# A change to a kernel

A Trainium2 kernel in Tile. Each change is traced through the code before it is run; then its result is given, and at the end why.

## The inputs

From the reference program:

~~~python
D_MODEL = 1024
BATCH = 1
SEQ = 2048
DEPTH = 1
HEAD_DIM = 64
FOX_HEADS = 8
DIFF_HEADS = 4
FOX_WIDTH = FOX_HEADS * HEAD_DIM
DIFF_WIDTH = DIFF_HEADS * 2 * HEAD_DIM
MIX_WIDTH = FOX_WIDTH + DIFF_WIDTH
IN_WIDTH = 3 * FOX_WIDTH + FOX_HEADS + 3 * DIFF_WIDTH
D_FF = ((8 * D_MODEL // 3 + 255) // 256) * 256
BLOCK_Q = 128
EPS = 1e-6
kernel_name = "fox_diffattn_hybrid_adaln"
_drawn_inputs = setup_inputs
def setup_inputs(seed: int = 0) -> dict:
    key = jax.random.key(seed)
    ks = jax.random.split(key, 20)
    f32 = jnp.float32
    nrm = lambda k, shape, s: jax.random.normal(k, shape, f32) * s
    d = D_MODEL
    return {
        "x": nrm(ks[0], (BATCH, SEQ, d), 1.0),
        "c": nrm(ks[1], (BATCH, d), 1.0),
        "ln1_g": 1.0 + nrm(ks[2], (DEPTH, d), 0.02),
        "ln2_g": 1.0 + nrm(ks[3], (DEPTH, d), 0.02),
        "w_ada": nrm(ks[4], (DEPTH, d, 6 * d), 0.5 * d ** -0.5),
        "b_ada": nrm(ks[5], (DEPTH, 6 * d), 0.02),
        "w_in": nrm(ks[6], (DEPTH, d, IN_WIDTH), d ** -0.5),
        "b_f": 1.5 + nrm(ks[7], (DEPTH, FOX_HEADS), 0.1),
        "fox_qk_g": 1.0 + nrm(ks[8], (DEPTH, 2, HEAD_DIM), 0.02),
        "diff_qk_g": 1.0 + nrm(ks[9], (DEPTH, 2, HEAD_DIM), 0.02),
        "diff_lam": nrm(ks[10], (DEPTH, 4, HEAD_DIM), 0.1),
        "diff_norm_g": 1.0 + nrm(ks[11], (DEPTH, 2 * HEAD_DIM), 0.02),
        "w_out": nrm(ks[12], (DEPTH, MIX_WIDTH, d), MIX_WIDTH ** -0.5),
        "w_gate": nrm(ks[13], (DEPTH, d, D_FF), d ** -0.5),
        "w_up": nrm(ks[14], (DEPTH, d, D_FF), d ** -0.5),
        "w_down": nrm(ks[15], (DEPTH, D_FF, d), D_FF ** -0.5),
    }
def setup_inputs(seed=0):
    import zlib
    import numpy as np
    out = dict(_drawn_inputs(seed))
    spreads = {}
    factors = {'ln1_g': 8.0,
     'ln2_g': 8.0,
     'b_f': 8.0,
     'fox_qk_g': 8.0,
     'diff_qk_g': 8.0,
     'diff_lam': 3.723,
     'diff_norm_g': 26.131}
    for name, (base, spread) in spreads.items():
        noise = np.random.default_rng([zlib.crc32(name.encode()), seed]).standard_normal(out[name].shape)
        drawn = base * np.exp(spread * noise) if base else spread * noise
        out[name] = __import__('jax').numpy.asarray(drawn.astype(out[name].dtype))
    for name, factor in factors.items():
        out[name] = (out[name] * factor).astype(out[name].dtype)
    return out
~~~

## The kernel

This version passes the check below. Parts that the changes do not touch are left out, as marked.

~~~python
import math
import concourse.bass as bass
import concourse.tile as tile
from concourse import mybir
from concourse.bass_isa import ReduceOp
from concourse.masks import make_identity
from concourse._compat import with_exitstack
F32 = mybir.dt.float32
F16 = mybir.dt.float16
BF16 = mybir.dt.bfloat16
I32 = mybir.dt.int32
AF = mybir.ActivationFunctionType
ALU = mybir.AluOpType
AX = mybir.AxisListType
P = 128
S = 2048
D = 1024
NB = S // P
KT = D // P
HD = 64
DFF = 2816
NFF = DFF // P
CH = 2
NCHUNK = NFF // CH
QC = 512
NQ = S // QC
EPS = 1e-6
OUTSPLIT = (3, 6, 11)
OTAGS = ("ip", "mx")
PVLAG = 3
MXLEAD = 4
TAIL = 20
INBEG = 25
UPG = 80
SHARE = 0.8
FIRST = 2
EARLY = (5,)
FTAGS = ("mx", "st")
PTAGS = ("ip", "pv", "pv")
XFIRST = (0,)
QORDER = (0, 1, 2, 3)
HILO = ("AG",)
GUARD = 2.0**-17
EXPMASK = 0x7F800000
PSHIFT = 5.0 * math.log(2.0)
NEG = -1.0e30
LAM0 = 0.8 - 0.6 * math.exp(-0.3 * 0)
AUGC = (2.0**10, 2.0**-1, 2.0**-12)
GROUPS = [("diff", i) for i in range(4)] + [("fox", i) for i in range(4)]
@with_exitstack
def trunk(ctx, tc, t):
    nc = tc.nc
    const = ctx.enter_context(tc.tile_pool(name="const", bufs=1))
    big = ctx.enter_context(tc.tile_pool(name="big", bufs=1))
    tiny = ctx.enter_context(tc.tile_pool(name="tiny", bufs=1))
    ps = ctx.enter_context(tc.tile_pool(name="ps", bufs=1, space=bass.MemoryType.PSUM))
    dram = ctx.enter_context(tc.tile_pool(name="dram", bufs=1, space=bass.MemoryType.DRAM))
    V, A, G, T = nc.vector, nc.scalar, nc.gpsimd, nc.tensor
    PSB = {"ip": 1, "st": 2, "pv": 2, "mx": 3}
    def bank(tag, dt=F32):
        n = 512 if dt == F32 else 1024
        return ps.tile([P, n], dt, tag=tag, bufs=PSB[tag], name=f"ps_{tag}")
    def small(n, tag, bufs=3, dt=F32):
        return tiny.tile([P, n], dt, tag=tag, bufs=bufs, name=f"t_{tag}")
    cells = const.tile([P, 128], F32, tag="cells", name="cells")
    ncell = [0]
    def cell(n):
        ncell[0] += n
        return cells[:, ncell[0] - n : ncell[0]]
    def keep(n, name, dt=F32):
        return const.tile([P, n], dt, tag=name, name=name)
    A.preload_act_table_set("natural_log_exp_and_others") if hasattr(A, "preload_act_table_set") else None
    idf = const.tile([P, P], F32, tag="idf", name="idf")
    make_identity(nc, idf)
    idh = const.tile([P, P], F16, tag="idh", name="idh")
    V.tensor_copy(idh, idf)
    ones = const.tile([P, 1], F32, tag="ones", name="ones")
    V.memset(ones, 1.0)
    idb = const.tile([P, P], BF16, tag="idb", name="idb")
    V.tensor_copy(idb, idf)
    masks = const.tile([P, QC + P], BF16, tag="masks", name="masks")
    maskq, maskk = masks[:, 0:QC], masks[:, QC:]
    def rowmax(am):
        g = small(1, "cm", bufs=4)
        G.partition_all_reduce(g, am, channels=P, reduce_op=ReduceOp.max)
        return g
    def spread(g):
        return g
    def colmax(am):
        return spread(rowmax(am))
    def pow2(src, s, inv, factor=1.0, up=13):
        tmp = small(1, "p2a")
        V.tensor_scalar(out=tmp, in0=src, scalar1=factor, scalar2=GUARD, op0=ALU.mult, op1=ALU.max)
        e = small(1, "p2b", dt=I32)
        V.tensor_scalar(out=e, in0=tmp.bitcast(I32), scalar1=EXPMASK, scalar2=None, op0=ALU.bitwise_and)
        x = small(1, "p2c", dt=I32)
        V.tensor_scalar(out=x, in0=e, scalar1=EXPMASK, scalar2=None, op0=ALU.bitwise_xor)
        V.tensor_scalar(out=s, in0=x.bitcast(F32), scalar1=2.0**up, scalar2=None, op0=ALU.mult)
        V.tensor_scalar(out=inv, in0=e.bitcast(F32), scalar1=2.0 ** -(up + 1), scalar2=None, op0=ALU.mult)
    def absmax(src):
        am = small(1, "am")
        V.tensor_reduce(out=am, in_=src, op=ALU.max, axis=AX.X, apply_absolute_value=True)
        return am
    def rsqrt(v, out, n):
        l = small(n, f"rl{n}")
        A.activation(l, v, AF.Ln, bias=0.0, scale=1.0)
        y = small(n, f"ry{n}")
        A.activation(y, l, AF.Exp, bias=0.0, scale=-0.5)
        q = small(n, f"rq{n}")
        V.tensor_tensor(out=q, in0=y, in1=y, op=ALU.mult)
        V.tensor_tensor(out=q, in0=q, in1=v, op=ALU.mult)
        V.tensor_scalar(out=q, in0=q, scalar1=-0.5, scalar2=1.5, op0=ALU.mult, op1=ALU.add)
        V.tensor_tensor(out=out, in0=y, in1=q, op=ALU.mult)
    def cast_scaled(eng, out, in_, s):
        if eng == "A":
            A.activation(out, in_, AF.Copy, bias=0.0, scale=s)
        else:
            G.tensor_scalar(out=out, in0=in_, scalar1=s, scalar2=0.0, op0=ALU.mult, op1=ALU.add)
    def sub_scaled(out, in_, s, hi):
        V.scalar_tensor_tensor(out=out, in0=in_, scalar=s, in1=hi, op0=ALU.mult, op1=ALU.subtract)
# ... lines 121 to 126 left out
    V.tensor_scalar(out=ce, in0=ce, scalar1=1.0, scalar2=None, op0=ALU.add)
    V.reciprocal(out=ce, in_=ce)
    V.tensor_tensor(out=cond, in0=ct, in1=ce, op=ALU.mult)
    w1 = ctx.enter_context(tc.tile_pool(name="w1", bufs=1))
    def stage():
        return w1.tile([P, 1024], F32, tag="S", bufs=3, name="stg")
    def mtile():
        return big.tile([P, 4096], F32, tag="M", bufs=4, name="mt")
    def htile():
        return big.tile([P, 4096], F32, tag="H", bufs=4, name="ht")
    xcs = []
    def load_x(c, blocks=range(4)):
        if len(xcs) == c:
            xcs.append((mtile if c else htile)().rearrange("p (b n) -> p b n", b=4))
        for j in blocks:
            r0 = (4 * c + j) * P
            nc.sync.dma_start(xcs[c][:, j, :], t["x"][r0 : r0 + P, :])
    def modulation_scale(ab):
        am = cell(2)
        V.tensor_reduce(out=am, in_=ab.rearrange("p (a k) -> p a k", a=2), op=ALU.max, axis=AX.X, apply_absolute_value=True)
        hb = cell(1)
        V.tensor_tensor(out=hb, in0=am[:, 0:1], in1=am[:, 1:2], op=ALU.add)
        V.tensor_copy(hb, colmax(hb))
        s = cell(1)
        inv = cell(1)
        pow2(hb, s, inv, factor=33.0)
        V.tensor_scalar(out=ab, in0=ab, scalar1=s, scalar2=None, op0=ALU.mult)
        return hb, inv
    def ada_step(acc, m, k):
        if k == 0:
            V.tensor_scalar(out=acc, in0=m, scalar1=cond[:, 0:1], scalar2=None, op0=ALU.mult)
        else:
            V.scalar_tensor_tensor(out=acc, in0=m, scalar=cond[:, k : k + 1], in1=acc, op0=ALU.mult, op1=ALU.add)
    def ada_columns(acc, q, ab):
        b = bank("ip")
        for i in range(KT):
            T.matmul(b[:, i : i + 1], lhsT=acc[:, i * P : (i + 1) * P], rhs=ones[:, 0:1], start=(i == 0), stop=True, skip_group_check=True)
        bb = bada[:, q * KT : (q + 1) * KT]
        if q % 3 == 0:
            V.tensor_tensor(out=ab[:, KT:], in0=b[:, 0:KT], in1=bb, op=ALU.add)
        else:
            V.tensor_tensor(out=ab[:, 0:KT], in0=b[:, 0:KT], in1=bb, op=ALU.add)
            g = lng[:, (q // 3) * KT : (q // 3 + 1) * KT]
            V.scalar_tensor_tensor(out=ab[:, 0:KT], in0=ab[:, 0:KT], scalar=1.0, in1=g, op0=ALU.add, op1=ALU.mult)
    ab1 = cell(2 * KT)
    uh = w1.tile([P, 4, 512], F32, tag="UH", bufs=1, name="uh")
    turn = {"u": 0, "h": 0}
    os_ = w1.tile([P, 2, 512], F32, tag="O", bufs=1, name="os")
    oo, sqs = os_[:, 0].rearrange("p (j n) -> p j n", j=4), os_[:, 1]
    def next_u():
        turn["u"] ^= 1
        return uh[:, turn["u"], :]
    def next_hl():
        turn["h"] ^= 1
        return uh[:, 2 + turn["h"], :].bitcast(F16)
    def norm_rows(xt, y):
        ss = small(1, "nss")
        sq = sqs.bitcast(F16)
        A.activation(sq, xt, AF.Square, bias=0.0, scale=1.0, accum_out=ss)
        v = small(1, "nv")
        V.tensor_scalar(out=v, in0=ss, scalar1=1.0 / D, scalar2=EPS, op0=ALU.mult, op1=ALU.add)
        r = small(1, "nr")
        rsqrt(v, r, 1)
        G.tensor_scalar(out=y, in0=xt, scalar1=r, scalar2=0.0, op0=ALU.mult, op1=ALU.add)
# ... lines 191 to 204 left out
        G.tensor_scalar(out=h[:, :, 0, col : col + P], in0=t3, scalar1=1.0, scalar2=0.0, op0=ALU.mult, op1=ALU.add)
        V.tensor_tensor(out=h[:, :, 1, col : col + P], in0=t3, in1=h[:, :, 0, col : col + P], op=ALU.subtract)
# ... lines 207 to 219 left out
        V.tensor_scalar(out=dng, in0=rv[:, 256:384], scalar1=1.0 - LAM0, scalar2=None, op0=ALU.mult)
        V.tensor_reduce(out=dmax, in_=dng, op=ALU.max, axis=AX.X, apply_absolute_value=True)
# ... lines 222 to 224 left out
        V.tensor_tensor(out=lp, in0=lv4[:, :, 0, :], in1=lv4[:, :, 1, :], op=ALU.mult)
        l2 = cell(2)
        V.tensor_reduce(out=l2, in_=lp, op=ALU.add, axis=AX.X)
        A.activation(l2, l2, AF.Exp, bias=0.0, scale=1.0)
        V.scalar_tensor_tensor(out=nlam, in0=l2[:, 1:2], scalar=-LAM0, in1=l2[:, 0:1], op0=ALU.add, op1=ALU.subtract)
    mixed = dram.tile([S, D], F32, tag="mixed", name="mixed")
    grow = dram.tile([4, D], F32, tag="grow", name="grow")
    cumd = dram.tile([P, 6 * P], F16, tag="cumd", name="cumd")
    hts = []
    def first_norm(blk):
        xt = xcs[blk // 4][:, blk % 4, :]
        norm_rows(xt, xt)
    def first_hT(blk):
        t32 = uh[:, 2 * blk : 2 * blk + 2, :].rearrange("p a n -> p (a n)") if blk < 2 else stage()
        to_hT(xcs[blk // 4][:, blk % 4, :], ab1, hts[blk // 4], (blk % 4) * P, t32, FTAGS[blk % len(FTAGS)] if blk < 4 * FIRST + 4 else "mx")
    vbound = cell(1)
    fgl = keep(NB * 8, "fgl")
    def stage_w(g, res):
        pieces = [("q", 0, P), ("k", P, P), ("v", 2 * P, P)] + ([("f", 3 * P, 8)] if g == 0 else [])
        st, am, sc = {}, {}, {}
        def source(j):
            return t["w_in"][g * 3 + j] if j < 3 else t["w_fg"]
        def fetch(j):
            st[j] = (stage() if j < 3 else os_[:, 0])[:, 0 : KT * pieces[j][2]]
            nc.sync.dma_start(st[j], source(j))
        def bound(j):
            if "info" not in res:
                res["info"] = {"inv": small(4, "winv", bufs=2)}
            am[j] = colmax(absmax(st[j]))
            sc[j] = small(1, "ws", bufs=6)
            if pieces[j][0] == "v":
                res["info"]["gm"] = am[j]
            pow2(am[j], sc[j], res["info"]["inv"][:, j : j + 1])
        def fetch_half():
            a, b = stage(), stage()
            for j in range(3):
                st[j] = (a, a, b)[j][:, (j % 2) * 512 : (j % 2) * 512 + 512]
                nc.sync.dma_start(st[j], source(j)[:, 512:1024])
        def split(j, h):
            nm, c0, n = pieces[j]
            w4 = whalf(g, h)
            st3 = st[j].rearrange("p (k n) -> p k n", n=n)
            if st3.shape[1] == KT:
                st3 = st3[:, 4 * h : 4 * h + 4, :]
            cast_scaled("G" if g else "A", w4[:, :, 0, c0 : c0 + n], st3, sc[j])
            sub_scaled(w4[:, :, 1, c0 : c0 + n], st3, sc[j], w4[:, :, 0, c0 : c0 + n])
        steps = [[], [(0, fetch_half)]]
        for j in range(len(pieces)):
            steps[0] += [(0, lambda j=j: fetch(j)), (1, lambda j=j: bound(j)), (1, lambda j=j: split(j, 0))]
            if g == 0:
                steps[0].append((1, lambda j=j: split(j, 1)))
            else:
                steps[1].append((1, lambda j=j: split(j, 1)))
        if g:
            steps[0].append((0, lambda: stage_w_scales(g, res["info"])))
        return steps
    wbuf = w1.tile([P, 3, 4 * 2 * 392], F16, tag="W", bufs=1, name="wbuf")
    def whalf(g, h):
        return wbuf[:, (2 * g + h) % 3].rearrange("p (k s n) -> p k s n", k=4, s=2)
# ... lines 284 to 288 left out
        V.tensor_scalar(out=vb, in0=info["gm"], scalar1=hb1, scalar2=1050.0, op0=ALU.mult, op1=ALU.mult)
        info["vb"] = vb
        d2 = small(2, "d2", bufs=2)
        V.tensor_scalar(out=d2, in0=ws2[:, 0:2], scalar1=hinv1, scalar2=None, op0=ALU.mult)
        V.reciprocal(out=d2, in_=d2)
        V.tensor_tensor(out=d2, in0=d2, in1=d2, op=ALU.mult)
        eps8 = small(8, "eps8", bufs=2)
        V.tensor_scalar(out=eps8.rearrange("p (a b) -> p a b", a=2), in0=d2.unsqueeze(2).broadcast_to([P, 2, 4]), scalar1=EPS, scalar2=None, op0=ALU.mult)
# ... lines 297 to 302 left out
        V.tensor_scalar(out=dv, in0=sv, scalar1=ws2[:, 2:3], scalar2=hinv1, op0=ALU.mult, op1=ALU.mult)
# ... lines 304 to 313 left out
    vts = w1.tile([P, 2, NB, 260], F16, tag="V", bufs=1, name="vts")
    def group_tiles(g):
        kind, i = GROUPS[g]
        maps = []
        for m in range(2):
            mt = mtile().bitcast(F16).rearrange("p (c n) -> p c n", c=4)
            maps.append(mt)
            QA, K2 = mt[:, 2, :], mt[:, 3, :]
            if kind == "diff":
# ... lines 323 to 334 left out
    def xx(mt):
        return mt[:, 0:2].rearrange("p c n -> p (c n)").rearrange("p (b a n) -> p b a n", b=NB, a=2)
    def vviews(kind, vt):
        if kind == "fox":
            v4 = vt.rearrange("p b (h n) -> p b h n", h=2)
            return v4, HD
        return vt.rearrange("p b (h n) -> p b h n", h=1), 2 * HD
    def inproj_pair(g, res, b0):
        kind, i = GROUPS[g]
        N = 392 if g == 0 else 384
        st = {}
        def project(b):
            if b == 0:
                st["u"] = next_u().rearrange("p (a b n) -> p a b n", a=2, b=2)
                st["v"] = w1.tile([P, 2, P], F32, tag="v32", bufs=1, name="v32")
# ... lines 350 to 355 left out
            for k in range(KT):
                for n, (hs, ws) in enumerate(((0, 0), (0, 1), (1, 0))):
                    T.matmul(pt[:, 0:N], lhsT=h4[:, k, hs, c : c + P], rhs=w4[k // 4][:, k % 4, ws, 0:N], start=(k == 0 and n == 0), stop=(k == KT - 1 and n == 2))
            A.activation(st["u"][:, :, b, :], pt[:, 0 : 2 * P].rearrange("p (a n) -> p a n", a=2), AF.Copy, bias=0.0, scale=1.0)
            A.activation(st["v"][:, b, :], pt[:, 2 * P : 3 * P], AF.Copy, bias=0.0, scale=info["dv"])
            if g == 0:
                V.scalar_tensor_tensor(out=fgl[:, blk * 8 : blk * 8 + 8], in0=pt[:, 384:392], scalar=info["df"], in1=bfr, op0=ALU.mult, op1=ALU.add)
        def split():
# ... lines 364 to 386 left out
            H = 2 * HD // W
# ... lines 388 to 393 left out
        def turn():
            maps, hl = res["maps"], st["hl"]
            for m in range(2):
                nc.sync.dma_start(xx(maps[m])[:, b0 : b0 + 2].rearrange("p b a n -> p (b a) n"), hl[:, m], transpose=True)
            if b0 % 4 == 2:
                c0 = (b0 - 2) * P
                for m in range(2):
                    x4 = xx(maps[m])[:, b0 - 2 : b0 + 2]
                    nc.sync.dma_start(maps[m][0:HD, 2, c0 : c0 + QC].rearrange("p (b n) -> p b n", b=4), x4[0:HD, :, 0])
                    nc.sync.dma_start(maps[m][0:HD, 3, c0 : c0 + QC].rearrange("p (b n) -> p b n", b=4), x4[HD:P, :, 1])
        return [(1, lambda: project(0)), (1, lambda: project(1)), (0.2, split)], (0.1, turn)
    def decay():
        scr = stage()
        def tile_(name):
            i = "aez".index(name)
            return scr[:, i * P : (i + 1) * P]
        x = fgl
        a = tile_("a")
        V.scalar_tensor_tensor(out=a, in0=x, scalar=-1.0, in1=x, op0=ALU.mult, op1=ALU.max)
        e = tile_("e")
        A.activation(e, a, AF.Exp, bias=0.0, scale=-1.0)
        V.tensor_scalar(out=a, in0=e, scalar1=2.0, scalar2=None, op0=ALU.add)
        V.reciprocal(out=a, in_=a)
        V.tensor_tensor(out=e, in0=e, in1=a, op=ALU.mult)
        z = tile_("z")
        V.tensor_tensor(out=z, in0=e, in1=e, op=ALU.mult)
        V.tensor_scalar(out=a, in0=z, scalar1=1.0 / 17, scalar2=1.0 / 15, op0=ALU.mult, op1=ALU.add)
# ... lines 421 to 423 left out
        V.tensor_tensor(out=a, in0=a, in1=e, op=ALU.mult)
        V.tensor_scalar(out=z, in0=x, scalar1=0.0, scalar2=None, op0=ALU.min)
        V.scalar_tensor_tensor(out=a, in0=a, scalar=-2.0, in1=z, op0=ALU.mult, op1=ALU.add)
# ... lines 427 to 432 left out
        V.tensor_tensor_scan(out=a, data0=one, data1=e, initial=0.0, op0=ALU.mult, op1=ALU.add)
# ... lines 434 to 439 left out
        V.tensor_scalar(out=a, in0=a, scalar1=car, scalar2=None, op0=ALU.add)
# ... lines 441 to 447 left out
    def max_part(g, maps, m, qc, j, n, st):
        K = 67 if GROUPS[g][0] == "diff" else 71
        QA, K2 = maps[m][:, 2, :], maps[m][:, 3, :]
        if j == 0 and n == 0:
            st[qc, m] = small(4, "mrow", dt=F16)
        if n == 0:
# ... lines 454 to 468 left out
    def max_row(maps, m, qc, st):
        QA = maps[m][:, 2, :]
        row = st[qc, m]
        b = bank("mx")
        for j in range(4):
            T.matmul(b[64:65, j * P : (j + 1) * P], lhsT=row[:, j : j + 1], rhs=idh, start=True, stop=True, skip_group_check=True)
        A.activation(QA[64:65, qc * QC : (qc + 1) * QC], b[64:65, :], AF.Copy, bias=0.0, scale=1.0)
    cnt = [0]
    pxs = w1.tile([P, PVLAG + 1, 3 * QC // 2], F32, tag="PX", bufs=1, name="pxs")
    def new_pvs(kind):
        W = HD if kind == "fox" else P
        per = 4 if kind == "fox" else 2
        return [bank("pv")[:, 0 : per * (W + 1)].rearrange("p (j n) -> p j n", j=per) for _ in range(4 // per)]
    def scores(g, maps, m, qc, kb):
        kind, _ = GROUPS[g]
        K = 67 if kind == "diff" else 71
# ... lines 485 to 504 left out
        (V if hilo[1] == "V" else G).tensor_tensor(out=pl[:, c0:QC], in0=p32[:, c0:QC], in1=ph[:, c0:QC], op=ALU.subtract)
        return ph, pl
    def weigh(g, vt, m, qc, kb, pvs, ph, pl):
# ... lines 508 to 511 left out
        for j in range(max(0, kb - 4 * qc), 4):
            pv = pvs[j // per]
            jj = j % per
            lhs_h, lhs_l = ph[:, j * P : (j + 1) * P], pl[:, j * P : (j + 1) * P]
            first = kb == 0 and jj == 0
            end = kb == 4 * qc + j
            T.matmul(pv[:, jj, :], lhsT=lhs_h, rhs=v4[:, kb, h, 0 : W + 1], start=first, stop=False, skip_group_check=True)
# ... lines 519 to 537 left out
        V.tensor_scalar(out=r, in0=r, scalar1=svi, scalar2=nlam, op0=ALU.mult, op1=ALU.mult)
# ... lines 539 to 543 left out
        V.tensor_reduce(out=ss, in_=sq.rearrange("p (j n) -> p j n", j=4), op=ALU.add, axis=AX.X)
        V.tensor_scalar(out=ss, in0=ss, scalar1=1.0 / P, scalar2=EPS, op0=ALU.mult, op1=ALU.add)
        rr = small(4, "drr", bufs=2)
        rsqrt(ss, rr, 4)
        G.tensor_tensor(out=o, in0=o, in1=dng.unsqueeze(1).broadcast_to([P, 4, P]), op=ALU.mult)
        V.tensor_tensor(out=o, in0=o, in1=rr.unsqueeze(2).broadcast_to([P, 4, P]), op=ALU.mult)
    ctxs = [{} for _ in GROUPS]
    NG = len(GROUPS)
    def plan_attention():
        st = {}
        steps, units = [], []
        for g in range(NG):
            for qc in QORDER:
                for m in range(2):
                    steps.append((g, qc, m, len(units)))
                    units += [(g, qc, m, kb) for kb in range(4 * qc + 4)]
        def pv(g, qc, m, kb):
# ... lines 561 to 572 left out
        def sc(g, qc, m, kb):
            st["p", g, qc, m, kb] = scores(g, ctxs[g]["maps"], m, qc, kb)
        at = [[] for _ in range(len(units) + PVLAG)]
        for g, qc, m, u0 in steps:
            parts = [(j, c) for j in range(4) for c in range(qc + 1)]
            for k, (j, c) in enumerate(parts):
                at[max(0, u0 - MXLEAD - len(parts) + k)].append((0.5, lambda g=g, qc=qc, m=m, j=j, c=c: max_part(g, ctxs[g]["maps"], m, qc, j, c, st)))
            at[max(0, u0 - MXLEAD)].append((0, lambda g=g, qc=qc, m=m: max_row(ctxs[g]["maps"], m, qc, st)))
        per = len(units) // NG
        cuts = [[] for _ in range(NG)]
        for n in range(len(units) + PVLAG):
            items = cuts[min(n // per, NG - 1)]
            items.append(at[n])
            if n < len(units):
                g, qc, m, kb = units[n]
                w = (4 - max(0, kb - 4 * qc)) / 4
                items[-1].append((w, lambda u=units[n]: sc(*u)))
            if n >= PVLAG:
                g, qc, m, kb = units[n - PVLAG]
                w = (4 - max(0, kb - 4 * qc)) / 4
                if m == 1 and kb == 4 * qc + 3:
                    w = -w
                items[-1].append((w, lambda u=units[n - PVLAG]: pv(*u)))
        return cuts
    def in_projection_items(g):
        kind, i = GROUPS[g]
        res = ctxs[g]
        def begin():
            res["maps"], res["vt"] = group_tiles(g)
            v4, W = vviews(kind, res["vt"])
            G.memset(v4[:, :, :, W : W + 1], 1.0)
        items = [(0, begin)]
        late = None
        for b0 in range(0, NB, 2):
            its, end = inproj_pair(g, res, b0)
            items.append(its[0])
            if late:
                items.append(late)
            items += its[1:]
            late = end
        items.append(late)
        return stage_w(g, res), items
    def run(*streams):
        tot = [max(sum(abs(w) for w, _ in s), 1e-9) for s in streams]
        done = [0.0] * len(streams)
        pos = [0] * len(streams)
        while True:
            live = [i for i, x in enumerate(streams) if pos[i] < len(x)]
            if not live:
                return
            i = min(live, key=lambda i: done[i] / tot[i])
            w, f = streams[i][pos[i]]
            f()
            pos[i] += 1
            done[i] += abs(w)
    load, items = in_projection_items(0)
    acc1 = htile()
    mod1 = {}
    run(load[0][-4:])
    for q in range(2):
        for k in range(KT):
            if k % 4 == 0:
                m4 = mtile().rearrange("p (a n) -> p a n", a=4)
            m = m4[:, k % 4, :]
            nc.sync.dma_start(m, t["w_ada1"][k][:, q * D : (q + 1) * D])
            ada_step(acc1[:, q * D : (q + 1) * D], m, k)
        ada_columns(acc1[:, q * D : (q + 1) * D], q, ab1)
        if q == 0:
            load_x(0, XFIRST)
    for j in XFIRST:
        first_norm(j)
    mod1["hb"], mod1["inv"] = modulation_scale(ab1)
    run(load[0][:-4])
    load_x(0, [j for j in range(4) if j not in XFIRST])
    items[0][1]()
    stage_w_scales(0, ctxs[0]["info"])
    hts.append(htile())
    for j in range(4):
        if j not in XFIRST:
            first_norm(j)
    load_x(1)
    for j in range(4):
        first_hT(j)
    small_values()
    n = (len(items) - 1) // NQ
    def first_rows(c):
        if c >= NQ:
            return []
        rows = [(0, lambda: hts.append(htile()))]
        for j in range(4 * c, 4 * c + 4):
            rows.append((1, lambda j=j: first_norm(j)))
            rows.append((1, lambda j=j: first_hT(j)))
        if c + 1 < NQ:
            rows.insert(3, (0, lambda: load_x(c + 1)))
        return rows
    def first_items(c):
        return items[1 + c * n : 1 + (c + 1) * n] if c + 1 < NQ else items[1 + c * n :]
    for c in range(FIRST):
        run(first_items(c), first_rows(c + 1))
    def ada_items(q):
        st = {}
        def step(k):
            if k == 0:
                st["acc"] = stage()
            m = stage()
            nc.sync.dma_start(m, t["w_ada2"][k][:, q * D : (q + 1) * D])
            ada_step(st["acc"], m, k)
        def end():
            for i in range(2):
                b = bank("ip")
                c = slice(i * 512, (i + 1) * 512)
                T.matmul(b[0:1, :], lhsT=ones[:, 0:1], rhs=st["acc"][:, c], start=True, stop=True)
                gr = stage()[0:1, :].rearrange("p (a n) -> p a n", a=2)
                nc.sync.dma_start(gr, t["rows2"][q : q + 1, :, c])
                V.tensor_tensor(out=gr[:, 0], in0=gr[:, 0], in1=b[0:1, :], op=ALU.add)
                if q == 1:
                    V.scalar_tensor_tensor(out=gr[:, 0], in0=gr[:, 0], scalar=1.0, in1=gr[:, 1], op0=ALU.add, op1=ALU.mult)
                nc.sync.dma_start(grow[(3, 2, 0, 1)[q], c].unsqueeze(0), gr[:, 0])
        return [(3, lambda: None)] + [(1, lambda k=k: step(k)) for k in range(KT)] + [(1, end)]
    wod = dram.tile([KT, P, 2 * D], F16, tag="wod", name="wod")
    wo = {}
    def wo_begin():
        wo["g"] = w1.tile([P, D], F32, tag="S", bufs=3, name="grep1")
        nc.sync.dma_start(wo["g"], grow[0:1, :].broadcast_to([P, D]))
        wo["m"] = cell(KT)
    def wo_max(k):
        st = stage()
        nc.sync.dma_start(st, t["w_out"][k])
        G.tensor_tensor(out=st, in0=st, in1=wo["g"], op=ALU.mult)
        V.tensor_reduce(out=wo["m"][:, k : k + 1], in_=st, op=ALU.max, axis=AX.X, apply_absolute_value=True)
    def wo_scale():
        wmx = cell(1)
        V.tensor_reduce(out=wmx, in_=wo["m"], op=ALU.max, axis=AX.X)
        wo["s"] = cell(1)
        wo["i"] = cell(1)
        pow2(colmax(wmx), wo["s"], wo["i"])
    def wo_split(k):
        st = stage()
        nc.sync.dma_start(st, t["w_out"][k])
        G.tensor_tensor(out=st, in0=st, in1=wo["g"], op=ALU.mult)
        hl = stage().bitcast(F16).rearrange("p (s n) -> p s n", s=2)
        cast_scaled("A", hl[:, 0, :], st, wo["s"])
        sub_scaled(hl[:, 1, :], st, wo["s"], hl[:, 0, :])
        nc.sync.dma_start(wod[k], hl.rearrange("p s n -> p (s n)"))
    cuts = plan_attention()
    flat = lambda x: [i for u in x for i in u]
    loads = [in_projection_items(g) for g in range(1, NG)]
    run(loads[0][0][0])
    tails = {}
    def part(items, share):
        goal = share * sum(w for w, _ in items)
        n = 0
        while n < len(items) and goal > 0:
            goal -= items[n][0]
            n += 1
        return items[:n], items[n:]
    for g in range(NG - 1):
        other = ada_items(g) if g < 4 else []
        if g == 2:
            other = [(1, decay)] + other
        if g == 4:
            other = [(0, wo_begin)] + [(1, lambda k=k: wo_max(k)) for k in range(KT)] + [(0, wo_scale)]
        if g == 5:
            other = [(1, lambda k=k: wo_split(k)) for k in range(KT)]
        head, tails[g + 1] = part(loads[g][1], SHARE)
        if g:
            run(flat(cuts[g][:PVLAG]))
            run(flat(cuts[g][PVLAG:TAIL]), tails[g])
        else:
            at = [0] + list(EARLY) + [TAIL]
            for c in range(FIRST, NQ):
                run(flat(cuts[0][at[c - FIRST] : at[c - FIRST + 1]]), first_items(c), first_rows(c + 1))
        run(flat(cuts[g][TAIL:INBEG]), loads[g][0][1])
        run(flat(cuts[g][INBEG:]), head, other, loads[g + 1][0][0] if g + 1 < NG - 1 else [])
    run(flat(cuts[NG - 1][:PVLAG]))
    wo4 = []
    for h in range(2):
        w = mtile().bitcast(F16).rearrange("p (k s n) -> p k s n", k=4, s=2)
        wo4.append(w)
        for k in range(4):
            nc.sync.dma_start(w[:, k].rearrange("p s n -> p (s n)"), wod[h * 4 + k])
    sm = cell(1)
    smi = cell(1)
    mb = cell(1)
    V.scalar_tensor_tensor(out=mb, in0=dmax, scalar=11.5, in1=vbound, op0=ALU.mult, op1=ALU.max)
    pow2(mb, sm, smi)
    do = cell(1)
    V.tensor_tensor(out=do, in0=smi, in1=wo["i"], op=ALU.mult)
    mod = vts[:, 0].rearrange("p b n -> p (b n)")[:, 0:4096].bitcast(F32)
    nc.sync.dma_start(mod, grow[2:4, :].rearrange("a n -> (a n)").unsqueeze(0).broadcast_to([P, 2 * D]))
    inv2 = cell(1)
    def mod_scale():
        am = small(2, "am2", bufs=1)
        V.tensor_reduce(out=am, in_=mod.rearrange("p (a n) -> p a n", a=2), op=ALU.max, axis=AX.X, apply_absolute_value=True)
        hb = small(1, "hb2", bufs=1)
        V.tensor_tensor(out=hb, in0=am[:, 0:1], in1=am[:, 1:2], op=ALU.add)
        s = small(1, "hs2", bufs=1)
        pow2(hb, s, inv2, factor=33.0)
        G.tensor_scalar(out=mod, in0=mod, scalar1=s, scalar2=0.0, op0=ALU.mult, op1=ALU.add)
    mod_scale()
    mods = [mod]
    x1s = []
    h2s = []
    def out_proj(blk):
        if blk % 4 == 0:
            x1s.append((mtile if blk == 12 else htile)().rearrange("p (b n) -> p b n", b=4))
        x1 = x1s[-1]
        j = blk % 4
        rows = slice(blk * P, (blk + 1) * P)
        nc.sync.dma_start(x1[:, j, :], t["x"][rows, :])
        mt = stage()
        nc.sync.dma_start(mt, mixed[rows, :])
        mh, mT = scr[:, 0], scr[:, 1 + blk % 2].rearrange("p s (k n) -> p s k n", k=KT)
        cast_scaled("A", mh[:, 0, :], mt, sm)
        sub_scaled(mh[:, 1, :], mt, sm, mh[:, 0, :])
        nc.sync.dma_start(mT.rearrange("p s k n -> p (s k) n"), mh.rearrange("p s n -> p (s n)"), transpose=True)
        for n in range(2):
            b = bank(OTAGS[(2 * blk + n) % len(OTAGS)] if blk >= OUTSPLIT[2] else "ip")
            for k in range(KT):
                w3 = wo4[k // 4][:, k % 4]
                for z, (ms, ws) in enumerate(((0, 0), (0, 1), (1, 0))):
                    T.matmul(b, lhsT=mT[:, ms, k, :], rhs=w3[:, ws, n * 512 : (n + 1) * 512], start=(k == 0 and z == 0), stop=(k == KT - 1 and z == 2))
            xs = x1[:, j, n * 512 : (n + 1) * 512]
            V.scalar_tensor_tensor(out=xs, in0=b, scalar=do, in1=xs, op0=ALU.mult, op1=ALU.add)
        norm_scale(blk)
    r2 = cell(NB)
    def norm_scale(blk):
        ss = small(1, "nss")
        A.activation(wide[:, 4096:4608].bitcast(F16), x1s[blk // 4][:, blk % 4, :], AF.Square, bias=0.0, scale=1.0, accum_out=ss)
        v = small(1, "nv")
        V.tensor_scalar(out=v, in0=ss, scalar1=1.0 / D, scalar2=EPS, op0=ALU.mult, op1=ALU.add)
        rsqrt(v, r2[:, blk : blk + 1], 1)
    def norm2(blk):
        y, hl = stage(), stage()
        V.scalar_tensor_tensor(out=y, in0=x1s[blk // 4][:, blk % 4, :], scalar=r2[:, blk : blk + 1], in1=mods[-1][:, 0:D], op0=ALU.mult, op1=ALU.mult)
        G.tensor_tensor(out=y, in0=y, in1=mods[-1][:, D:], op=ALU.add)
        hl = hl.bitcast(F16).rearrange("p (k s n) -> p k s n", k=KT, s=2)
        y3 = y.rearrange("p (k n) -> p k n", k=KT)
        A.activation(hl[:, :, 0, :], y3, AF.Copy, bias=0.0, scale=1.0)
        V.tensor_tensor(out=hl[:, :, 1, :], in0=y3, in1=hl[:, :, 0, :], op=ALU.subtract)
        nc.sync.dma_start(h2view(blk // 4)[:, blk % 4], hl.rearrange("p k s n -> p (k s n)"), transpose=True)
    def h2view(tck):
        return h2s[tck].bitcast(F16).rearrange("p (b k n) -> p b k n", b=4, n=P)
    ends = []
    for n, u in enumerate(cuts[NG - 1]):
        ends += [n + 1] * sum(w < 0 for w, _ in u)
    ends = ends[-4:]
    last = cuts[NG - 1]
    outs = [(1, lambda blk=blk: out_proj(blk)) for blk in range(NB)]
    run(flat(last[PVLAG:TAIL]), tails[NG - 1])
    wide = w1.tile([P, 4704], F32, tag="W", bufs=1, name="wide")
    scr = wide[:, 0:3072].bitcast(F16).rearrange("p (a s n) -> p a s n", a=3, s=2)
    gub = w1.tile([P, 2048], F32, tag="UH", bufs=1, name="gub")
    gus = [gub]
    gm2 = cell(1)
    sets = [{"gu": [{} for _ in range(CH)], "dn": [{} for _ in range(CH)]} for _ in range(NCHUNK)]
    def gu_load(c, f, w):
        e = sets[c]["gu"][f]
        if w == 0:
            e["gi"] = small(2, "gi", bufs=5)
            e["g"] = gus[(c * CH + f) % 3].bitcast(F16).rearrange("p (w k s n) -> p w k s n", w=2, k=KT, s=2)
        e[w] = {"st": stage()}
        nc.sync.dma_start(e[w]["st"], t["w_gate" if w == 0 else "w_up"][c * CH + f])
        e[w]["am"] = absmax(e[w]["st"])
    def gu_row(c, f, w):
        e = sets[c]["gu"][f][w]
        e["am"] = rowmax(e["am"])
    def gu_scale(c, f, w):
        e = sets[c]["gu"][f]
        e[w]["s"] = small(1, "ws", bufs=6)
        inv = e["gi"][:, w : w + 1]
        pow2(spread(e[w]["am"]), e[w]["s"], inv)
        V.tensor_scalar(out=inv, in0=inv, scalar1=inv2, scalar2=None, op0=ALU.mult)
    def gu_split(c, f, w):
        e = sets[c]["gu"][f]
        st3 = e[w]["st"].rearrange("p (k n) -> p k n", k=KT)
        cast_scaled("A", e["g"][:, w, :, 0, :], st3, e[w]["s"])
        sub_scaled(e["g"][:, w, :, 1, :], st3, e[w]["s"], e["g"][:, w, :, 0, :])
    def dn_load(c, f):
        e = sets[c]
        if f == 0:
            e["dam"] = small(CH, "dam", bufs=2)
        e["dn"][f]["st"] = stage()
        nc.sync.dma_start(e["dn"][f]["st"], t["w_down"][c * CH + f])
        V.tensor_reduce(out=e["dam"][:, f : f + 1], in_=e["dn"][f]["st"], op=ALU.max, axis=AX.X, apply_absolute_value=True)
        G.tensor_tensor(out=e["dn"][f]["st"], in0=e["dn"][f]["st"], in1=grep2, op=ALU.mult)
    def dn_row(c):
        e = sets[c]
        am1 = small(1, "dam1", bufs=2)
        V.tensor_reduce(out=am1, in_=e["dam"], op=ALU.max, axis=AX.X)
        e["dam"] = rowmax(am1)
    def dn_scale(c):
        e = sets[c]
        dw = small(1, "dw", bufs=2)
        V.tensor_scalar(out=dw, in0=spread(e["dam"]), scalar1=gm2, scalar2=None, op0=ALU.mult)
        e["s"] = small(1, "dws", bufs=2)
        e["di"] = small(1, "di", bufs=3)
        pow2(dw, e["s"], e["di"])
    def dn_split(c, f):
        e = sets[c]["dn"][f]
        e["d"] = dnb[:, (c * CH + f) % 3]
        cast_scaled("A", e["d"][:, 0, :], e["st"], sets[c]["s"])
        sub_scaled(e["d"][:, 1, :], e["st"], sets[c]["s"], e["d"][:, 0, :])
    def gate_up(c, f, tck, w):
        e = sets[c]["gu"][f]
        h4 = h2view(tck)
        b = bank("st" if w == 0 else "pv")
        for k in range(KT):
            for z, (ws, hs) in enumerate(((0, 0), (0, 1), (1, 0))):
                T.matmul(b.rearrange("p (b n) -> p b n", b=4), lhsT=e["g"][:, w, k, ws, :], rhs=h4[:, :, 2 * k + hs, :], start=(k == 0 and z == 0), stop=(k == KT - 1 and z == 2))
        return b
    def swiglu(c, f, bs):
        gi = sets[c]["gu"][f]["gi"]
        a32 = act[:, 0].rearrange("p (f n) -> p f n", f=CH)
        A.activation(sls[:, f], bs[0], AF.Silu, bias=0.0, scale=gi[:, 0:1])
        V.scalar_tensor_tensor(out=a32[:, f, :], in0=bs[1], scalar=gi[:, 1:2], in1=sls[:, f], op0=ALU.mult, op1=ALU.mult)
    def act_row():
        return rowmax(absmax(act[:, 0]))
    def act_split(c, g):
        a32 = act[:, 0]
        s = small(1, "as", bufs=3)
        ai = small(1, "ai", bufs=3)
        pow2(spread(g), s, ai)
        V.tensor_tensor(out=ai, in0=ai, in1=sets[c]["di"], op=ALU.mult)
        nact[0] ^= 1
        aT = act[:, 1 + nact[0]].bitcast(F16).rearrange("p (s f n) -> p s f n", s=2, f=CH)
        hi, lo = (aT[:, z].rearrange("p f n -> p (f n)") for z in range(2))
        cast_scaled("A", hi, a32, s)
        sub_scaled(lo, a32, s, hi)
        return aT, ai
    def down(c, tck, j0, aT, ai):
        dn = [e["d"] for e in sets[c]["dn"]]
        for j in range(j0, j0 + 2):
            for n in range(2):
                b = bank("mx")
                for f in range(CH):
                    for z, (as_, ws) in enumerate(((0, 0), (0, 1), (1, 0))):
                        T.matmul(b, lhsT=aT[:, as_, f, j * P : (j + 1) * P], rhs=dn[f][:, ws, n * 512 : (n + 1) * 512], start=(f == 0 and z == 0), stop=(f == CH - 1 and z == 2))
                xs = x1s[tck][:, j, n * 512 : (n + 1) * 512]
                V.scalar_tensor_tensor(out=xs, in0=b, scalar=ai, in1=xs, op0=ALU.mult, op1=ALU.add)
            if c == NCHUNK - 1:
                blk = tck * 4 + j
                nc.sync.dma_start(t["out"][blk * P : (blk + 1) * P, :], x1s[tck][:, j, :])
    def first_weights():
        for w in range(2):
            gu_load(0, 0, w)
            gu_row(0, 0, w)
            gu_scale(0, 0, w)
            gu_split(0, 0, w)
    run(flat(last[TAIL : ends[1]]), outs[0 : OUTSPLIT[0]])
    run(flat(last[ends[1] : ends[2]]), outs[OUTSPLIT[0] : OUTSPLIT[1]])
    h2s.append(htile())
    early = [(1, lambda blk=blk: norm2(blk)) for blk in range(4)] + [(1, first_weights)]
    run(flat(last[ends[2] :]), outs[OUTSPLIT[1] : OUTSPLIT[2]], early)
    run(outs[OUTSPLIT[2] : 13])
    h2s.append(mtile())
    run(outs[13:], [(1, lambda blk=blk: norm2(blk)) for blk in range(4, 8)])
    grep2 = w1.tile([P, D], F32, tag="O", bufs=1, name="grep2")
    nc.sync.dma_start(grep2, grow[1:2, :].broadcast_to([P, D]))
    V.tensor_reduce(out=gm2, in_=grep2, op=ALU.max, axis=AX.X, apply_absolute_value=True)
    gum = mtile()
    gus += [gum[:, 0:2048], gum[:, 2048:4096]]
    nc.sync.dma_start(gus[2], mod)
    mods.append(gus[2])
    act = wide[:, 0:3072].rearrange("p (a n) -> p a n", a=3)
    sls = wide[:, 3072:4096].rearrange("p (f n) -> p f n", f=2)
    dnb = w1.tile([P, 3, 2, D], F16, tag="PX", bufs=1, name="dnb")
    nact = [0]
    for w in range(2):
        gu_load(0, 1, w)
        gu_row(0, 1, w)
        gu_scale(0, 1, w)
        gu_split(0, 1, w)
    for f in range(CH):
        dn_load(0, f)
    dn_row(0)
    dn_scale(0)
    for f in range(CH):
        dn_split(0, f)
    def weight_steps(c):
        n = c + 1
        st = [[] for _ in range(20)]
        if n < NCHUNK:
            plan = {
                0: (gu_load, 0, 0), 2: (gu_row, 0, 0), 3: (gu_scale, 0, 0), 4: (gu_split, 0, 0),
                1: (gu_load, 0, 1), 5: (gu_row, 0, 1), 6: (gu_scale, 0, 1), 7: (gu_split, 0, 1),
                8: (dn_load, 0), 9: (dn_load, 1), 10: (dn_row,), 11: (dn_scale,), 12: (dn_split, 0),
                13: (gu_load, 1, 0), 14: (gu_row, 1, 0), 15: (gu_scale, 1, 0), 16: (gu_split, 1, 0),
            }
            for k, (f, *a) in plan.items():
                st[k].append(lambda f=f, a=a: f(n, *a))
            for k, (f, *a) in {14: (gu_load, 1, 1), 15: (gu_row, 1, 1), 16: (gu_scale, 1, 1), 17: (gu_split, 1, 1), 18: (dn_split, 1)}.items():
                st[k].append(lambda f=f, a=a: f(n, *a))
        return st
    work = [(c, tck) for c in range(NCHUNK) for tck in range(NQ)]
    prev = None
    steps = [[] for _ in range(20)]
    for c, tck in work + [(NCHUNK, 0)]:
        late = []
        if tck == 0:
            late = steps[16:]
            steps = weight_steps(c)
        if c == 0 and tck == 0:
            for n in (2, 3):
                h2s.append(w1.tile([P, 4096], F32, tag="V", bufs=1, name="h2n") if n == 2 else mtile())
                for blk in range(4 * n, 4 * n + 4):
                    norm2(blk)
        more = c < NCHUNK
        bs = {}
        for q in range(4):
            if more:
                bs[q % 2] = gate_up(c, q // 2, tck, q % 2)
            if prev:
                if q == 0:
                    g = act_row()
                elif q == 1:
                    got = act_split(prev[0], g)
                else:
                    down(*prev, 2 * (q - 2), *got)
            if more and q % 2 == 1:
                swiglu(c, q // 2, bs)
            for f in steps[4 * tck + q] + (late[q] if late and q < 2 else []):
                f()
            if late and q == 3:
                for f in late[2]:
                    f()
        prev = (c, tck)
def kernel(**inputs):
    import numpy as np
    import concourse.bacc as _bacc
    import concourse.tile as _tile
    from concourse.bass_utils import run_bass_kernel_spmd as _run
    def arr(n):
        return np.asarray(inputs[n])
    x = arr("x").reshape(S, D)
    col = lambda a: np.ascontiguousarray(a.reshape(-1, P).T)
    w_ada = arr("w_ada")[0].reshape(KT, P, 6, D)
    b_ada = arr("b_ada")[0]
    w_in = arr("w_in")[0]
    blocks = []
    for kind, i in GROUPS:
        base = (1544, 2056, 2568) if kind == "diff" else (0, 512, 1024)
        blocks += [w_in[:, o + i * P : o + (i + 1) * P] for o in base]
    fold = lambda w: np.ascontiguousarray(w.reshape(KT, P, -1).transpose(1, 0, 2)).reshape(P, -1)
    ffold = lambda w: np.ascontiguousarray(w.reshape(KT, P, NFF, P).transpose(2, 1, 0, 3)).reshape(NFF, P, KT * P)
    pos = np.arange(S, dtype=np.float64)
    slopes = 2.0 ** (-8.0 * np.arange(1, 5) / 4)
    one = np.ones(S)
    augq_d = np.stack([np.stack([0 * one, one, -s * pos]) for s in slopes])
    augk_d = np.stack([np.stack([-one, s * pos, one]) for s in slopes])
    augc = np.stack([0 * one] + [c * one for c in AUGC] + [-one])
    hb = np.arange(P)
    sel = ((hb[:, None] // 16 == hb[None, :] // 16) & (hb[:, None] < hb[None, :]))
    maskq = np.where(hb[None, :] > hb[:, None], NEG, 0.0)
    f32 = np.float32
    data = {
        "x": x,
        "cols": np.concatenate([col(arr(n)) for n in ("c", "ln1_g", "ln2_g")] + [col(b_ada)[:, i * KT : (i + 1) * KT] for i in (0, 1, 2, 3, 4, 5)], axis=1),
        "rows2": np.stack([np.stack([b_ada[i * D : (i + 1) * D], arr("ln2_g")[0]]) for i in (3, 4, 2, 5)]),
        "rows": np.concatenate([arr(n).ravel() for n in ("fox_qk_g", "diff_qk_g", "diff_norm_g", "diff_lam", "b_f")]).reshape(1, -1),
        "w_ada1": np.ascontiguousarray(w_ada[:, :, 0:2]).reshape(KT, P, 2 * D),
        "w_ada2": np.ascontiguousarray(w_ada[:, :, [3, 4, 2, 5]]).reshape(KT, P, 4 * D),
        "w_in": np.stack([fold(b) for b in blocks]),
        "w_fg": fold(w_in[:, 1536:1544]),
        "w_out": arr("w_out")[0].reshape(KT, P, D),
        "w_gate": ffold(arr("w_gate")[0]),
        "w_up": ffold(arr("w_up")[0]),
        "w_down": arr("w_down")[0].reshape(NFF, P, D),
        "augq_d": augq_d.astype(np.float16),
        "augk_d": augk_d.astype(np.float16),
        "augc": augc.astype(np.float16),
        "sel": sel.astype(f32),
        "masks": np.concatenate([np.zeros((P, QC - P)), maskq, maskq.T], axis=1).astype(mybir.dt.np(BF16)),
    }
    nc = _bacc.Bacc("TRN2", target_bir_lowering=False, num_devices=1)
    arrays, t = {}, {}
    for name, a in data.items():
        a = np.ascontiguousarray(a)
        arrays[f"in_{name}_dram"] = a
        t[name] = nc.dram_tensor(f"in_{name}_dram", a.shape, mybir.dt.from_np(a.dtype), kind="ExternalInput").ap()
    t["out"] = nc.dram_tensor("out_0_dram", (S, D), F32, kind="ExternalOutput").ap()
    with _tile.TileContext(nc, schedule_with_timeline_sim=True) as tc:
        trunk(tc, t)
    r = _run(nc, [arrays], core_ids=[0])
    return np.asarray(r.results[0]["out_0_dram"]).reshape(1, S, D)
~~~

## The check

Each version is built for the chip and then run in the instruction-level simulator with its race detector on. The run must end, and the outputs must be finite and agree with the reference within bounds. A version can fail by a data race, a semaphore race, a deadlock, NaN or inf, wrong values, a read of memory that it has not written, or a refusal by the build. The simulator fills memory that was never written with NaN and refuses most reads of bytes that still belong to an earlier tile. Tile gives a tile its slot at its first write; tiles of one tag take their slots in the order in which the code first writes them, while other ready work may be reordered; a deadlock over slots is found when the kernel is built.

## Change 1, to the kernel above

~~~diff
--- before.py
+++ after.py
@@ -805,7 +805,7 @@
     def norm2(blk):
         y, hl = stage(), stage()
         V.scalar_tensor_tensor(out=y, in0=x1s[blk // 4][:, blk % 4, :], scalar=r2[:, blk : blk + 1], in1=mods[-1][:, 0:D], op0=ALU.mult, op1=ALU.mult)
-        G.tensor_tensor(out=y, in0=y, in1=mods[-1][:, D:], op=ALU.add)
+        V.tensor_tensor(out=y, in0=y, in1=mods[-1][:, D:], op=ALU.add)
         hl = hl.bitcast(F16).rearrange("p (k s n) -> p k s n", k=KT, s=2)
         y3 = y.rearrange("p (k n) -> p k n", k=KT)
         A.activation(hl[:, :, 0, :], y3, AF.Copy, bias=0.0, scale=1.0)
@@ -972,11 +972,6 @@
         if tck == 0:
             late = steps[16:]
             steps = weight_steps(c)
-        if c == 0 and tck == 0:
-            for n in (2, 3):
-                h2s.append(w1.tile([P, 4096], F32, tag="V", bufs=1, name="h2n") if n == 2 else mtile())
-                for blk in range(4 * n, 4 * n + 4):
-                    norm2(blk)
         more = c < NCHUNK
         bs = {}
         for q in range(4):
@@ -991,6 +986,10 @@
                     down(*prev, 2 * (q - 2), *got)
             if more and q % 2 == 1:
                 swiglu(c, q // 2, bs)
+            if c == 0 and tck < 2:
+                if q == 0:
+                    h2s.append(mtile() if tck else w1.tile([P, 4096], F32, tag="V", bufs=1, name="h2n"))
+                norm2(8 + 4 * tck + q)
             for f in steps[4 * tck + q] + (late[q] if late and q < 2 else []):
                 f()
             if late and q == 3:
~~~

### Trace

1. The diff, hunk by hunk.
   - Hunk 1, `norm2`: the add of `mods[-1][:, D:]` into `y` moves from GpSimd to the Vector engine. It touches tag "S" and the second half of `mods[-1]`.
   - Hunk 2: the block before `q` that made `h2s[2]` and `h2s[3]` and ran `norm2(8..15)` is removed.
   - Hunk 3: in trips c=0, tck=0 and 1, each q runs one `norm2(8 + 4 * tck + q)`, after `gate_up`/`swiglu` and before `steps[4 * tck + q]`. The tile (tag "V" or "M") is made at q=0.

2. Hunk 1. The operands are fp32 [128, 1024], all in SBUF and all starting at partition 0. The Trainium skill's hang rule for two SBUF inputs needs different start quadrants, so it does not apply. The preceding Vector instruction writes `y`, and Tile orders that read after write. This add is legal.

3. Is each h2 tile ready for its reader? `gate_up(0, f, 2, w)` reads `h2s[2]`, filled by norm2(8..11) in tck=0. `gate_up(0, f, 3, w)` reads `h2s[3]`, filled by norm2(12..15) in tck=1. The list indices are appended in order 2, 3. Tag "V" is claimed after `nc.sync.dma_start(gus[2], mod)` has been written in the code, so the old `mod` view is no longer needed. Closed.

4. What does `mods[-1]` hold? `mods.append(gus[2])`, which is `gum[:, 2048:4096]`. Who writes it next? `e["g"] = gus[(c * CH + f) % 3]` with c=1, f=0 gives index 2. The plan has `4: (gu_split, 0, 0)`, so at tck=1, q=0 `gu_split(1, 0, 0)` writes w=0. That is 8·2·128 = 2048 fp16, or 1024 fp32: exactly `mods[-1][:, 0:D]`, the scale. Norm2(12) is written just before it, and norm2(13), (14) and (15) after it. Those three would read fp16 weight pairs as fp32. In the old code all eight norm2 calls came first.

5. Magnitude of that, if reached: `pow2` brings the fp16 peaks below 2^15, so read as fp32 a typical exponent gives about 2^80 to 2^110. The fp16 cast in `hl[:, :, 0, :]` cannot hold this. Bad numbers would follow, if the build gets there.

6. Does tag "S" (`bufs=3`) still suffice? Norm2 takes two stages, `y` and `hl`; `gu_load` takes one and holds it until its `gu_split`. First writes, in code order:
   - q=0: y8, hl8 (both freed after the transpose), then A = stage of `gu_load(1, 0, 0)`. A's last readers are the cast and subtract at step 4.
   - q=1: y9, hl9 use the two other slots and free. Then B = stage of `gu_load(1, 0, 1)`, by `1: (gu_load, 0, 1)`. B's last readers are at step 7.
   - q=2: A and B are held; y10 takes the third slot. hl10 is first written by `A.activation(hl[:, :, 0, :], y3, ...)`, which reads y10, so y10 cannot be freed before hl10 has a slot. hl10 therefore needs A or B to be freed.

7. Can A be freed by letting ready work run ahead? Its cast in `gu_split(1, 0, 0)` writes `gus[2]` w=0, the columns that norm2(11) and norm2(12) read earlier in the code. Tile holds that write until those reads are done. Norm2(11) writes y11, which needs an "S" slot and is first written after hl10. Hence hl10 waits for A, A waits for norm2(11)'s read, and that waits for y11 behind hl10. B offers no way out: its cast writes w=1, which is `mods[-1][:, D:]`, read by the add of norm2(11) and (12). The circle closes.

8. Were the slots free on entry, and did the old order avoid this? The prologue's stages end at `dn_split(0, f)` before the loop. In the old order norm2(8..15) took and freed pairs while neither A nor B existed. Later pipeline loads peak at three: for example A at 0, B at 1, A freed at 4, B at 7, `dn_load` at 8 and 9. So three slots were exactly enough without norm2 among them.

9. Weighing: the cyclic wait in steps 6 and 7 arises at norm2(10), before the overwritten scale of step 4 is ever read, and holds on every schedule, since it rests on slots and recorded dependencies. The overwritten scale ranks second and would show as inf or NaN. The forecast is a deadlock over the "S" slots, found when the kernel is built.

Verdict before the run: it deadlocks (chance of passing: 2 in 100).

### Result

The version deadlocked.

~~~text
DeadlockException: Deadlock detected!
Tile stg_22987 (needed by I-22990, InstActivation from kernel.py::811) is waiting for a slot of tag 'S' of pool 'w1' (bufs=3); all of that tag's slots are held by stg_22919, stg_22957, stg_22986.
If the tiles on a line above must be live at the same time, raise bufs= for their tag or give some of them another tag.
  line 1053, in kernel: with _tile.TileContext(nc, schedule_with_timeline_sim=True) as tc:
~~~

## Trying a fix

Step 6 found it: stg_22987 is hl10, which I-22990 writes; stg_22919 and stg_22957 are likely A and B, stg_22986 y10. A pair needs two free slots until A's split, and step 4's scale must outlive every norm2. All eight therefore precede that split, with B loaded later.

~~~diff
--- before.py
+++ after.py
@@ -956,5 +956,5 @@
             plan = {
                 0: (gu_load, 0, 0), 2: (gu_row, 0, 0), 3: (gu_scale, 0, 0), 4: (gu_split, 0, 0),
-                1: (gu_load, 0, 1), 5: (gu_row, 0, 1), 6: (gu_scale, 0, 1), 7: (gu_split, 0, 1),
+                5: (gu_row, 0, 1), 6: (gu_scale, 0, 1), 7: (gu_split, 0, 1),
                 8: (dn_load, 0), 9: (dn_load, 1), 10: (dn_row,), 11: (dn_scale,), 12: (dn_split, 0),
                 13: (gu_load, 1, 0), 14: (gu_row, 1, 0), 15: (gu_scale, 1, 0), 16: (gu_split, 1, 0),
@@ -962,5 +962,5 @@
             for k, (f, *a) in plan.items():
                 st[k].append(lambda f=f, a=a: f(n, *a))
-            for k, (f, *a) in {14: (gu_load, 1, 1), 15: (gu_row, 1, 1), 16: (gu_scale, 1, 1), 17: (gu_split, 1, 1), 18: (dn_split, 1)}.items():
+            for k, (f, *a) in {4: (gu_load, 0, 1), 14: (gu_load, 1, 1), 15: (gu_row, 1, 1), 16: (gu_scale, 1, 1), 17: (gu_split, 1, 1), 18: (dn_split, 1)}.items():
                 st[k].append(lambda f=f, a=a: f(n, *a))
         return st
@@ -987,8 +987,9 @@
             if more and q % 2 == 1:
                 swiglu(c, q // 2, bs)
-            if c == 0 and tck < 2:
-                if q == 0:
-                    h2s.append(mtile() if tck else w1.tile([P, 4096], F32, tag="V", bufs=1, name="h2n"))
-                norm2(8 + 4 * tck + q)
+            if c == 0 and tck == 0:
+                if q % 2 == 0:
+                    h2s.append(mtile() if q else w1.tile([P, 4096], F32, tag="V", bufs=1, name="h2n"))
+                for blk in range(8 + 2 * q, 10 + 2 * q):
+                    norm2(blk)
             for f in steps[4 * tck + q] + (late[q] if late and q < 2 else []):
                 f()
~~~

In trip 0 only A stays in tag "S" while each norm2 uses the other two slots, so hl never waits for A. All reads of mods[-1] precede gu_split(1, 0, 0) at step 4 in the code, which also closes the scale overwrite. B is now loaded at step 4, after A's split and before its row at step 5. Later peaks stay at three slots. The remaining risk is a wait through the changed order of small tags, which looks slight. Chance of passing: 91 in 100.

The patched version passed the check.

The run confirms that the repaired order builds and that the values agree; the version was not run on a chip. The patch cures the fault. It gives up the spread over two trips: trip 0 now carries two `norm2` calls per `q`. In every chunk `(gu_load, 0, 1)` also moves from step 1 to step 4, one step before its row, though only c=0 needs that. The parts of the patch were not tested apart.

## Why change 1 failed

Within a tag, first writes keep code order, by the stated Tile behaviour, so hl10 cannot be passed by y11. When hl10 waits, all three slots are held, and each holder's release depends on hl10 or on a tile behind it, so none is ever freed. The activation that writes hl10 reads y10; A's split must follow reads in norm2(11) and (12); and B's split must follow the adds of norm2(8) to (15). In the patched version A's split also follows later norm2 calls, but two slots stay free for them, so their tiles are written and A is released. Before the change, norm2(8..15) stood ahead of every load of the loop, with all three "S" slots free for the pairs, and ahead of the split that overwrites `gus[2]`.

On a chip. The build stops while the instructions are being ordered, so no program exists and nothing reaches a chip.

The trace in hindsight. Steps 6 and 7 decided it, and the run bears them out.

Step 8's "peak at three" is true of slots held, but its example holds at most two; three are held at 14, with `dn_load` f=1 and both f=1 weight stages. By code order a fourth tile follows: the next chunk's `gu_load` at 0 is written before the `late` split of 16, and it only waits for that split, which needs no new "S" slot.

Step 5's "2^80 to 2^110" fits only the s=0 halves; s=1 residuals read far smaller.

The second fault, the scale overwritten before norm2(13) to (15), never reached a run. The patched version lacks it: norm2(15) is in trip 0 at q=3, and the first split into `gus[2]` comes at step 4, in trip 1.

To carry over. When work that takes slots of a tag is spread among pipeline loads of that tag, count the live tiles at each step, and check whether the holder's release must wait for a later call of that same work, here through the buffer it overwrites.
